# A change to a kernel

A Trainium2 kernel in raw Bass. Each change is traced through the code before it is run; then its result is given, and at the end why.

## The inputs

From the reference program:

~~~python
D_MODEL = 1024
BATCH = 1
SEQ = 512
DEPTH = 1
CHUNK = 64
N_LEFT_CHUNKS = 8
BAND = (N_LEFT_CHUNKS + 1) * CHUNK
A_HEADS = 8
A_HEAD_DIM = 64
A_WIDTH = A_HEADS * A_HEAD_DIM
REL_CLIP = 256
B_HEADS = 8
B_HEAD_DIM = 64
B_WIDTH = B_HEADS * B_HEAD_DIM
IDX_HEADS = 8
IDX_DIM = 32
TOPK_MAX = 256
Q_BLOCK = 128
ROPE_THETA = 500000.0
ROT_DIM_B = B_HEAD_DIM // 4
ROT_DIM_IDX = IDX_DIM // 4
EPS = 1e-6
NEG = -1e30
SPLIT_SIZES = (
    A_WIDTH, A_WIDTH, A_WIDTH, A_WIDTH,
    B_WIDTH, B_HEAD_DIM, B_HEAD_DIM, B_WIDTH,
    IDX_HEADS * IDX_DIM, IDX_DIM, IDX_HEADS,
    D_MODEL, D_MODEL,
)
IN_WIDTH = sum(SPLIT_SIZES)
DEPTH_2 = 2
N_MIXERS = 2
N_A_LAYERS = (DEPTH_2 + 1) // 2
N_B_LAYERS = DEPTH_2 // 2
HG_HEADS = 6
HG_KDIM = 128
HG_VDIM = 128
HG_CHUNK = 64
HG_F = HG_HEADS * HG_KDIM
HG_V = HG_HEADS * HG_VDIM
MLA_HEADS = 6
MLA_Q_LORA = 384
MLA_KV_LORA = 256
MLA_NOPE = 128
MLA_ROPE = 64
MLA_QK = MLA_NOPE + MLA_ROPE
MLA_VDIM = 128
ROPE_THETA_2 = 10000.0
MIX_W = 768
def setup_inputs(seed=0):
    out = dict(first_inputs(seed))
    for name, value in second_inputs(seed + 1).items():
        if name != "x":
            out[name + "_2"] = value
    return out
def setup_inputs(seed=0):
    import zlib
    import numpy as np
    out = dict(_drawn_inputs(seed))
    spreads = {}
    factors = {'norm_gain': 3.452,
     'b_merge': 8.0,
     'rel_bias': 5.569,
     'mix_norm_g_2': 3.402,
     'ffn_norm_g_2': 2.84,
     'mem_norm_g_2': 8.0,
     'mem_q_norm_g_2': 8.0,
     'mem_k_norm_g_2': 8.0,
     'conv_b_2': 2.913,
     'hg_lb_logits_2': 2.902,
     'hg_out_norm_g_2': 4.622,
     'mla_qa_norm_g_2': 8.0,
     'mla_kva_norm_g_2': 8.0,
     'mla_q_norm_g_2': 8.0,
     'mla_k_norm_g_2': 8.0}
    for name, (base, spread) in spreads.items():
        noise = np.random.default_rng([zlib.crc32(name.encode()), seed]).standard_normal(out[name].shape)
        drawn = base * np.exp(spread * noise) if base else spread * noise
        out[name] = __import__('jax').numpy.asarray(drawn.astype(out[name].dtype))
    for name, factor in factors.items():
        out[name] = (out[name] * factor).astype(out[name].dtype)
    return out
~~~

## The kernel

This version passes the check below. Parts that the changes do not touch are left out, as marked.

~~~python
import itertools
from contextlib import ExitStack
import numpy as np
import concourse.bass as bass
from concourse import mybir
F32 = mybir.dt.float32
F32R = mybir.dt.float32r
I32 = mybir.dt.int32
I8 = mybir.dt.int8
ALU = mybir.AluOpType
ACT = mybir.ActivationFunctionType
P = 128
TOK = 512
NT = TOK // P
D = 1024
KD = D // P
# ... lines 17 to 22 left out
DH = 64
# ... lines 24 to 26 left out
MEM = 256
HG = 6
LEVELS = [64, 32, 16, 8, 4, 2, 1]
MLH = 6
FF = 22
RING = 4
# ... lines 33 to 45 left out
        self.slabs, self.banks, self.kts, self.empties = slabs, banks, kts, empties
        self.done = slabs[-1] + 1
    def bank(self, t=0):
        return PLACE[self.banks[t]]
def plan_stream():
    jobs, emptied, place, before, n, u, at_ = {}, [], [], [], 0, 0, 0
# ... lines 52 to 57 left out
        for _ in range(nbank):
# ... lines 59 to 128 left out
JOBS, EMPTIED, PLACE, BEFORE, NSLAB = plan_stream()
# ... lines 130 to 136 left out
    for group, names, parts, m, nt in (("mk", [f"mk{l}{k}" for l in range(2) for k in range(2)], 1, 2, MEM // P),
                                       ("qm0", ["qm00", "qm01"], 1, 2, NT), ("hoa", ["ho0", "ho1", "ho2"], 1, 1, NT),
                                       ("hob", ["ho3", "ho4"], 1, 1, NT), ("hoc", ["ho5"], 1, 1, NT),
                                       ("cq", ["cq"], 3, 1, NT), ("ckv", ["ckv"], 2, 1, NT),
                                       ("qm1", ["qm10", "qm11"], 1, 2, NT), ("qn", [f"qn{h}" for h in range(MLH)], 2, 1, NT),
                                       ("kn", [f"kn{h}" for h in range(MLH)], 1, 1, NT)):
# ... lines 143 to 161 left out
def build(nc, stream, xt_in, memt_in, pars, convp, consts, rope_tabs, toep, masks8, resets, cz_in, pos_in, out):
    with ExitStack() as ctx:
# ... lines 164 to 176 left out
        WL = at("WL", [P, SPLIT, SLAB], 72, F32R)
        CONST = at("CONST", [P, 7, P], 80)
        IDENT, ONES, BONES, ROTB, ROTI, ROTM, CHB = (CONST[:, i, :] for i in range(7))
# ... lines 180 to 183 left out
        SB = at("SB", [P, 2, TOK], 90)
        PB = at("PB", [P, 3, TOK], 94)
        PT = at("PT", [P, 2, TOK], 100)
        SQ = at("SQ", [P, 2, TOK], 104)
        RS = at("RS", [P, TOK], 108)
        TMP = at("TMP", [P, 2, TOK], 110)
# ... lines 190 to 230 left out
        HK, HQ = HKQ[:, 0:HG, :], HKQ[:, HG:2 * HG, :]
        HV = at("HV", [P, NT, HG * P], A0 + 44)
# ... lines 233 to 237 left out
        QX = at("QX", [P, TOK], A0 + 76)
# ... lines 239 to 241 left out
        GH = at("GH", [P, FF, TOK], A0 + 0, F32R)
# ... lines 243 to 262 left out
        YLM = at("YLM", [P, 2, TOK], A0 + 68, F32R)
# ... lines 264 to 269 left out
        SC = [bank(f"SC{i}") for i in range(2)]
        TB = bank("TB")
        OB = bank("OB")
        DB = [DBS[:, i, :] for i in range(4)] + [TB[:, :]]
        RB = [TB, OB]
        RH = [RS, SB[:, 1, :]]
        LOGIT = (SC[0], SC[1], TB, OB)
        RELU = (SB[:, 0, :], SB[:, 1, :], PB[:, 0, :], PB[:, 1, :])
        SUMS_AT = {"mk": (SC[0], 0), "qm0": (SC[0], 16), "hoa": (TB, 16), "hob": (TB, 32), "hoc": (TB, 40),
# ... lines 279 to 293 left out
        raw_in = [sem(f"raw_in{i}") for i in range(RING)]
        hi_done = sem("hi_done")
        lo_done = sem("lo_done")
        slab_used = sem("slab_used")
# ... lines 298 to 312 left out
        hs_rb = sem("hs_rb")
# ... lines 314 to 346 left out
        hs_done = sem("hs_done")
# ... lines 348 to 354 left out
        lv_cp = sem("lv_cp")
# ... lines 356 to 380 left out
        PROB = (PB[:, 0, :], PB[:, 1, :], PB[:, 2, :], RS[:, :])
# ... lines 382 to 434 left out
        segments, g = {}, 0
# ... lines 436 to 448 left out
        def _(sp):
# ... lines 450 to 457 left out
            with sp.Fori(1, NSLAB // RING) as it:
                for j in range(RING):
                    sp.wait_ge(lo_done, it * RING + (j - RING + 1))
# ... lines 461 to 467 left out
        def _(pool):
            def low(j, n):
                s = j % SPLIT
                pool.wait_ge(hi_done, n + 1)
                nc.gpsimd.tensor_tensor(WL[:, s, :], RAW[:, j, :], WH[:, s, :].bitcast(F32),
                                        ALU.subtract).then_inc(lo_done, 1)
            def lows(first, end):
                a, b = -(-first // RING), end // RING
                for n in range(first, a * RING):
                    low(n % RING, n)
                with pool.Fori(a, b) as it:
                    for j in range(RING):
                        low(j, it * RING + j)
                for n in range(b * RING, end):
                    low(n % RING, n)
            s0 = JOBS["hg0"].slabs[0]
            lows(0, JOBS["za7"].done + SPLIT)
            lows(JOBS["za7"].done + SPLIT, s0)
            pool.wait_ge(decays_ready, 1)
            pool.wait_ge(exp_done, segments["m0"][-1][1]["g"] + 1)
            for h in range(HG):
                b = HB[:, h, :]
                for l in range(8):
# ... lines 491 to 498 left out
                        ev = e.rearrange("p (n s m) -> p n s m", s=2, m=m)
                        ref = bv[:, :, 0, m - 1:m].broadcast_to([P, TOK // (2 * m), m])
                        nc.gpsimd.tensor_tensor(ev[:, :, 1, :], bv[:, :, 1, :], ref, ALU.subtract)
                        nc.gpsimd.tensor_tensor(ev[:, :, 0, :], ref, bv[:, :, 0, :], ALU.subtract).then_inc(lv_e, 1)
                    else:
# ... lines 504 to 513 stand in the diff
        def _(pe):
            mm = nc.tensor.matmul
            def wait_empty(u):
                if BEFORE[u] is not None:
                    who, c = EMPTIED[BEFORE[u]]
                    pe.wait_ge(act_emptied if who == "act" else dve_emptied, c)
            def feature_job(*args, **kw):
                for _ in feature_tiles(*args, **kw):
                    pass
            def feature_tiles(name, hi, lo, n=TOK, xready=None, inputs=None):
                job = JOBS[name]
                u = job.banks[0]
                wait_empty(u)
                o = DB[job.bank()][:, 0:n]
                for k in range(job.kts):
                    sl = job.slabs[k // 8]
                    s, c = sl % SPLIT, slice(P * (k % 8), P * (k % 8) + P)
                    if k % 8 == 0:
                        pe.wait_ge(lo_done, sl + 1)
                    if xready is not None:
                        pe.wait_ge(xl_done, xready + k + 1)
                    if inputs is not None:
                        pe.wait_ge(*inputs(k))
                    mm(o, WH[:, s, c], hi(k), start=(k == 0), stop=False)
                    mm(o, WH[:, s, c], lo(k), start=False, stop=False)
                    last = mm(o, WL[:, s, c], hi(k), start=False, stop=(k == job.kts - 1))
                    if k % 8 == 7 or k == job.kts - 1:
                        last.then_inc(slab_used, 1)
                    yield
            def packed_job(name, operands):
                for _ in packed_tiles(name, operands):
                    pass
            def packed_tiles(name, operands):
# ... lines 547 to 550 left out
                for a, (hi, lo) in enumerate(operands):
                    wait_empty(job.banks[a])
                    o = DB[job.bank(a)][:, :]
                    for k in range(job.kts):
# ... lines 555 to 558 left out
                        last = mm(o, WL[:, s, c], hi(k), start=False, stop=(k == job.kts - 1))
                    if a == len(operands) - 1:
                        last.then_inc(slab_used, 1)
# ... lines 562 to 565 left out
            def token_tiles(name, hi, lo, n, tiles=NT, xready=None):
                job = JOBS[name]
                per = job.kts // len(job.slabs)
                for j, sl in enumerate(job.slabs):
                    pe.wait_ge(lo_done, sl + 1)
                    s = sl % SPLIT
                    for kk in range(per):
                        k = j * per + kk
                        if xready is not None:
                            pe.wait_ge(xl_done, xready + k + 1)
                        for t in range(tiles):
                            if k == 0:
                                wait_empty(job.banks[t])
                            o = DB[job.bank(t)][:, 0:n]
                            c, ts = slice(n * kk, n * kk + n), slice(P * t, P * t + P)
                            mm(o, hi(k)[:, ts], WH[:, s, c], start=(k == 0), stop=False)
                            mm(o, lo(k)[:, ts], WH[:, s, c], start=False, stop=False)
                            last = mm(o, hi(k)[:, ts], WL[:, s, c], start=False, stop=(k == job.kts - 1))
                        if kk == per - 1:
                            last.then_inc(slab_used, 1)
                        yield
            def xh(k):
                return XH[:, k, :]
            def xl(k):
                return XL[:, k, :]
            def sum_cols(o, sq, mat, start=True, stop=True, step=None):
                m, nt = mat.shape[-1], sq.shape[-1] // P
                for t in range(nt):
                    c = t * (step or m)
                    last = mm(o[:, c:c + m], sq[:, P * t:P * t + P], mat, start=start and t == 0,
                              stop=stop and t == nt - 1)
                return last
            def spread(o, src):
                for t in range(src.shape[-1] // P):
                    last = mm(o[:, P * t:P * t + P], src[:, P * t:P * t + P], IDENT, start=True, stop=True)
                return last
            def norm_sum(q, n=TOK):
                pe.wait_ge(acc_done, ACC[q] + (KD - 1 if q in SQB else 1))
                if q == 3:
                    sum_cols(SC[0][:, 4:8], TMP[:, 1, 0:n], ONES[:, 0:1]).then_inc(ss_done, 1)
                else:
                    sum_cols(SC[0], PB[:, 0 if q in SQB else 2, 0:n], ONES[:, 0:1]).then_inc(ss_done, 1)
            def norm_spread(q, n=TOK):
                pe.wait_ge(rs_ready, q + 1)
                if q == 3:
# ... lines 611 to 617 stand in the diff
                for k in range(n + 3):
                    if k < n:
                        pair = seg[k]
                        if pair[0]["scored"] > 0:
                            pe.wait_ge(bm_done, pair[0]["scored"])
                        for a in range(len(pair[0]["qk"])):
                            for s in pair:
# ... lines 625 to 631 stand in the diff
                        pe.wait_ge(pt_done, pair[0]["g"] // 2 + 1)
                        if pair[0]["first"] and pair[1]["left"]:
                            pe.wait_ge(o_out, pair[1]["left"])
                        nv = len(pair[0]["v"])
                        _, pt = flipped(pair[0])
                        for t in range(nv):
                            for e, s in enumerate(pair):
                                last = mm(s["o"], s["v"][t], pt[:, e, P * t:P * t + P], start=(t == 0), stop=(t == nv - 1))
                        last.then_inc(pv_done, 1)
                    if 2 <= k < n + 2:
                        pair = seg[k - 2]
                        if pair[0]["g"]:
                            pe.wait_ge(pt_done, pair[0]["g"] // 2)
                        tb, _ = flipped(pair[0])
                        for e, s in enumerate(pair):
                            pe.wait_ge(nrm_done, s["g"] + 1)
                            for t in range(s["w"] // P):
                                last = nc.tensor.transpose(tb[:, e, P * t:P * t + P], PROB[s["g"] % 4][:, P * t:P * t + P], IDENT)
                        last.then_inc(tr_done, 1)
            def rotate(r, mat, src, ready):
# ... lines 652 to 654 left out
                mm(RB[r % 2 if r < 8 else 0][:, :], mat, src, start=True, stop=True).then_inc(rot_done, 1)
            def emptied(name, by=act_emptied):
                return by, EMPTIED[JOBS[name].banks[-1]][1]
            def head_sum(group, a, part=0):
                q0, names, m, nt = GROUPS[group]
                bank_, c0 = SUMS_AT[group]
                idxs = HEADS[names[a]][1]
                c = c0 + m * nt * a
                o, idx = bank_[:, c:c + m * nt], idxs[part]
                mat = BONES[:, 0:P:DH] if m == 2 else ONES[:, 0:1]
                sq = (TMP[:, int(names[a][2]) % 2, :] if group[:2] == "ho" else square_at(idx))[:, 0:P * nt]
                pe.wait_ge(hs_sq, idx + 1)
                if group == "qn":
                    o = bank_[:, c0 + 8 * (a // 2) + (a % 2) * (part == 0):c0 + 8 * (a // 2) + 8]
                    mat = BONES[:, 0:P:DH] if part else mat
                    sum_cols(o, sq, mat, part == 0 and a == 0, part == 1 and a == MLH - 2, 2).then_inc(hs_ss, 1)
                else:
                    sum_cols(o, sq, mat, part == 0, part == len(idxs) - 1).then_inc(hs_ss, 1)
# ... lines 673 to 683 stand in the diff
            norm_spread(0)
            feature_job("vbiw", xh, xl, xready=0)
            feature_job("iq0", xh, xl)
            pe.wait_ge(*emptied("vbiw"))
            for t in range(NT):
                last = nc.tensor.transpose(TB[:, 128 * t:128 * t + 72], SQ[0:72, 1, P * t:P * t + P], IDENT[0:72, 0:72])
            last.then_inc(vb_turned, 1)
            for k in ("iq1", "ik", "kb"):
                feature_job(k, xh, xl)
            pe.wait_ge(tabs_in, 16 * 6)
            pe.wait_ge(vb_turned, 2)
            rotate(0, ROTI, IQ[:, 0, :], emptied("iq0"))
            rotate(1, ROTI, IQ[:, 1, :], emptied("iq1"))
            feature_job("qa0", xh, xl)
            rotate(2, ROTI, IK[:, :], emptied("ik"))
            rotate(3, ROTB, KBT[:, :], emptied("kb"))
            feature_job("qa1", xh, xl)
# ... lines 701 to 703 left out
            for i in range(1, NT):
                for four in range(IDXH // 4):
                    if n:
                        pe.wait_ge(irelu_done, n)
                    for h in range(4):
                        r = slice(IDXD * h, IDXD * h + IDXD)
                        mm(LOGIT[h][:, 0:P * (i + 1)], IQ[r, four, P * i:P * i + P], IK[r, 0:P * (i + 1)],
                           start=True, stop=True).then_inc(ilog_done, 1)
                        n += 1
                    feature_job(fill[n // 4 - 1], xh, xl)
            token_job("va", xh, xl, 512)
            for g in ("qb", "ga", "gb"):
                for k in range(4):
                    feature_job(f"{g}{k}", xh, xl)
                    if g == "gb":
                        rotate(4 + k, ROTB, QB[:, k, :], emptied(f"qb{k}"))
# ... lines 720 to 726 stand in the diff
                if k == 0:
                    pe.wait_ge(o_out, 8)
                packed_job(f"pab{k}", [(lambda j: YAH[:, j, :], lambda j: YAL[:, j, :]),
                                       (lambda j: YBH[:, j, :], lambda j: YBL[:, j, :])])
            pe.drain().then_inc(arena_free, 1)
            for k in range(KD):
                feature_job(f"o1_{k}", lambda j: MH[:, j, :], lambda j: ML[:, j, :],
                            inputs=(lambda j: (zb_used, j + 1)) if k == 0 else None)
                if k == 0:
                    norm_sum(1, MEM)
                if k == 2:
                    norm_spread(1, MEM)
            def memory_halves(l):
                return lambda j: MXH[:, j, MEM * l:MEM * l + MEM], lambda j: MXL[:, j, MEM * l:MEM * l + MEM]
            for k in range(2):
                feature_job(f"mk0{k}", *memory_halves(0), n=MEM, xready=XLB[1])
            norm_sum(2)
            norm_sum(3)
            token_job("mv0", *memory_halves(0), MEM, tiles=2)
            for k in range(2):
                feature_job(f"mk1{k}", *memory_halves(1), n=MEM, xready=XLB[1] + KD)
            pe.wait_ge(std_done, 4)
            for a in range(2):
                head_sum("mk", a)
            token_job("mv1", *memory_halves(1), MEM, tiles=2)
# ... lines 752 to 754 left out
            feature_job("qm00", xh, xl, inputs=lambda j: emptied(f"o1_{j}", dve_emptied))
            for a in range(2, 4):
                head_sum("mk", a)
            feature_job("qm01", xh, xl)
            for k in range(HG):
                feature_job(f"hf{k}", xh, xl)
                if k == 0:
                    for a in range(4):
                        head_spread(f"mk{a // 2}{a % 2}")
                if k == 1:
                    for a in range(2):
                        head_sum("qm0", a)
                if k == 3:
                    for a in range(2):
                        head_spread(f"qm0{a}")
# ... lines 770 to 776 stand in the diff
                for l in range(10):
                    if h and l == 6:
                        if h == 4:
                            pe.wait_ge(hs_std, HEADS["ho2"][0] + 1)
                        head_sum(*(("hoa", h - 1) if h <= 3 else ("hob", h - 4)))
                    if (h, l) in SPREAD_AT:
                        a = SPREAD_AT.index((h, l))
                        if a:
                            pe.wait_ge(hs_done, HEADS[f"ho{a - 1}"][0] + 1)
                        head_spread(f"ho{a}", DB[1])
                    if n >= 2:
                        pe.wait_ge(lv_cp, n - 1)
                    o = SC[n % 2]
                    pe.wait_ge(lv_w, n + 1)
                    for t in range(NT):
                        c = slice(P * t, P * t + P)
                        if l < 7:
                            later = PB[:, n % 3, c].rearrange("p (n s m) -> p n s m", s=2, m=LEVELS[l])[:, :, 1, :]
                            last = mm(o[:, DH * t:DH * t + DH], PB[:, n % 3, c], later, start=True, stop=True)
                        elif l == 7:
                            last = mm(o[:, c], HK[:, h, c], HQ[:, h, c], start=True, stop=True)
                    if l == 8:
                        for a, (j, i) in enumerate(((0, 1), (1, 2), (2, 3))):
                            mm(o[:, P * a:P * a + P], KX[:, P * j:P * j + P], QX[:, P * i:P * i + P], start=True, stop=True)
                        last = mm(o[:, 3 * P:4 * P], KX2[:, 0, :], QX[:, 2 * P:3 * P], start=True, stop=True)
                    if l == 9:
                        mm(o[:, 0:P], KX2[:, 1, :], QX[:, 3 * P:4 * P], start=True, stop=True)
                        last = mm(o[:, P:2 * P], KX2[:, 2, :], QX[:, 3 * P:4 * P], start=True, stop=True)
                    last.then_inc(lv_mm, 1)
                    n += 1
                    if l == 0:
                        gate = feature_tiles(f"hg{h}", xh, xl)
                    for _ in range(GATE_AT.count(l)):
# ... lines 810 to 825 stand in the diff
            first, second = (feature_tiles(f"wo0{k}", lambda j: YH[:, WO0[j], :],
                                           lambda j: YL[:, YLSLOT[WO0[j]], :] if WO0[j] < HG else YLM[:, WO0[j] - HG, :],
                                           inputs=output_ready) for k in range(2))
            for _ in range(2):
                next(first)
            head_spread("ho3", DB[2])
            head_spread("ho4", DB[3])
            for _ in range(3):
# ... lines 834 to 836 left out
            for _ in range(5):
                next(second)
            head_spread("ho5", SC[0])
            for _ in itertools.chain(first, second):
                pass
            def tail(l, hi, lo, ni, inputs, jobs=range(KD)):
                for k in jobs:
                    feature_job(f"wo{l}{k}", hi, lo, inputs=inputs if k == 0 else None)
                feature_job(f"ua{l}_0", xh, xl, inputs=lambda j: emptied(f"wo{l}{j}", dve_emptied))
                norm_sum(ni)
                for k, _ in enumerate(feature_tiles(f"ub{l}_0", xh, xl)):
                    if k == 3:
                        norm_spread(ni)
                feature_job(f"ua{l}_1", xh, xl)
                feature_job(f"ub{l}_1", xh, xl)
                ja = JOBS[f"ua{l}_0"]
                s0, u0 = ja.slabs[0], ja.banks[0]
                d0 = EMPTIED[u0 - 4][1]
                with pe.Fori(1, FF // 2) as it:
                    for j in range(4):
                        pe.wait_ge(dve_emptied, it * 4 + (d0 + j))
                        pe.wait_ge(lo_done, it * 4 + (s0 + j + 1))
                        s = (s0 + j) % SPLIT
                        for k in range(KD):
# ... lines 861 to 864 left out
                            last = mm(o, WL[:, s, c], xh(k), start=False, stop=(k == KD - 1))
                        last.then_inc(slab_used, 1)
                jd = JOBS[f"dn{l}0"]
                s0, u0 = jd.slabs[0], jd.banks[0]
                d0 = EMPTIED[BEFORE[u0]][1]
                with pe.Fori(0, KD // 4) as it:
                    for j in range(4):
                        pe.wait_ge(dve_emptied, it * 4 + (d0 + j))
                        o = DB[j][:, :]
                        for k in range(FF):
# ... lines 875 to 882 left out
                            last = mm(o, WL[:, s, c], GH[:, k, :], start=False, stop=(k == FF - 1))
                            if k % 8 == 7 or k == FF - 1:
                                last.then_inc(slab_used, 1)
# ... lines 886 to 940 left out
            sum_cols(SC[0][:, 72:76], PB[:, 2, :], BONES[:, 0:1]).then_inc(kpe_ss, 1)
# ... lines 942 to 970 left out
        def _(act):
            A = nc.scalar.activation
            split_next = [0]
            def high(n, turn=0, turns=0):
                if n >= SPLIT:
                    act.wait_ge(slab_used, turn * turns + (n - SPLIT + 1))
                act.wait_ge(raw_in[n % RING], turn * (16 * turns // RING) + 16 * (n // RING + 1))
                A(WH[:, n % SPLIT, :], RAW[:, n % RING, :], ACT.Copy).then_inc(hi_done, 1)
# ... lines 979 to 982 left out
            def job_ready(name):
                split_past(name)
                act.wait_ge(slab_used, JOBS[name].done)
# ... lines 986 to 988 left out
            def norm_squares(ni, src, ready, n=TOK, tiles=range(KD)):
                for k in tiles:
# ... lines 991 to 993 left out
                    A(SQ[:, k % 2, 0:n] if k else PB[:, 0, 0:n], src(k), ACT.Square).then_inc(sq_done, 1)
            def norm_std(ni, n=TOK):
# ... lines 996 to 1002 left out
                A(NR[:, 0:n // P, 0], SC[0][:, 0:n // P], ACT.Sqrt, scale=1.0 / D, bias=col("eps")).then_inc(std_done, 1)
# ... lines 1004 to 1020 left out
            def head_square(idx, src, n=TOK):
# ... lines 1022 to 1027 left out
                A(square_at(idx)[:, 0:n], src, ACT.Square).then_inc(hs_sq, 1)
            def group_std(group, scale, eps):
# ... lines 1030 to 1035 left out
                bank_, c = SUMS_AT[group]
# ... lines 1037 to 1039 left out
            def attention(seg, after=None, ending=None):
                n = len(seg)
                for k in range(n + 1):
                    if k == n and ending is not None:
                        ending()
                    if k < n:
                        for s in seg[k]:
                            g = s["g"]
                            act.wait_ge(bm_done, g + 1)
                            if g >= 4:
                                act.wait_ge(tr_done, g // 2 - 1)
                            A(PROB[g % 4][:, 0:s["w"]], SHIFT[g % 4][:, 0:s["w"]], ACT.Exp, scale=-1.0,
                              bias=ST[:, g % 4:g % 4 + 1], accum_out=ST[:, 8 + g % 4:9 + g % 4]).then_inc(exp_done, 1)
                            if after is not None:
                                after(s)
                    if k >= 1:
                        s = seg[k - 1][0]
                        act.wait_ge(tr_done, s["g"] // 2 + 1)
                        if s["g"]:
                            act.wait_ge(pv_done, s["g"] // 2)
                        tb, pt = flipped(s)
                        A(pt, tb, ACT.Copy).then_inc(pt_done, 1)
# ... lines 1062 to 1109 left out
            def next_bias(s):
                done, at_ = divmod(s["g"] // 2 - 5, 4)
# ... lines 1112 to 1118 left out
            act.wait_ge(pv_done, segments["ab"][-1][0]["g"] // 2 + 1)
            for a in range(2):
                act.dma_start(MRAW[a][:, :, :], memt_in[:, 4 * a:4 * a + 4, :]).then_inc(mem_in, 16)
            for k in range(KD):
# ... lines 1123 to 1131 left out
                A(PB[:, 1, MEM * (k % 2):MEM * (k % 2) + MEM] if k else PB[:, 0, 0:MEM], memory(k), ACT.Square).then_inc(sq_done, 1)
            act.wait_ge(arena_free, 1)
            act.wait_ge(lb_done, 1)
            for k in range(KD):
                for a in range(3 * k, min(3 * k + 3, 2 * KD)):
                    l, j = a // KD, a % KD
                    A(MXH[:, j, MEM * l:MEM * l + MEM], memory(j), ACT.Identity, scale=col(f"mem{l}", j)).then_inc(xh_done, 1)
# ... lines 1139 to 1150 left out
            def memory_squares(l):
                for k in range(2):
                    act.wait_ge(dve_emptied, EMPTIED[JOBS[f"mk{l}{k}"].banks[0]][1])
# ... lines 1154 to 1166 left out
            group_std("mk", 1.0 / DH, 0)
# ... lines 1168 to 1170 left out
            for k in range(HG):
# ... lines 1172 to 1178 left out
            for k in range(HG):
                act.wait_ge(act_emptied, EMPTIED[JOBS[f"hf{k}"].banks[0]][1])
                A(HB[:, k, :], HB[:, k, :], ACT.Ln, scale=LBC[:, 30 + k:31 + k], bias=LBC[:, 24 + k:25 + k]).then_inc(hf_ln, 1)
            for k in range(HG):
                split_past(f"hq{k}")
                act.wait_ge(rscaled, HG + k + 1)
                A(HQ[:, k, :], DB[JOBS[f"hq{k}"].bank()], ACT.Silu).then_inc(act_emptied, 1)
            def values(k):
                for t in range(NT):
                    A(HV[:, t, 384 * k:384 * k + 384], DB[JOBS[f"hv{k}"].bank(t)][:, 0:384], ACT.Identity,
# ... lines 1189 to 1200 stand in the diff
                values(1)
                act.wait_ge(act_emptied, EMPTIED[JOBS["hv1"].banks[-1]][1])
                act.wait_ge(lv_e, 1)
                A(EX[0][:, :], SB[:, 0, :], ACT.Exp).then_inc(lv_x, 1)
            attention(segments["m0"], next_slab, values_and_first_level)
            def head_out(h):
                act.wait_ge(ho_mm, h + 1)
                A(HQ[:, h, :], OB[:, :], ACT.Copy).then_inc(ho_out, 1)
                act.wait_ge(ho_out, h + 1)
                square(h, HQ[:, h, :])
            def square(use, src):
                if use >= 2:
                    act.wait_ge(hs_ss, HEADS[f"ho{use - 2}"][1][0] + 1)
                A(TMP[:, use % 2, :], src, ACT.Square).then_inc(hs_sq, 1)
            def output_high(h, bank_):
                act.wait_ge(out_made, h + 1)
                A(YH[:, h, :], bank_, ACT.Copy).then_inc(yh_made, 1)
            def gate_tanh(h):
                act.wait_ge(rscaled, 2 * HG + h + 1)
                A(HGT[:, h, :], DB[JOBS[f"hg{h}"].bank()], ACT.Tanh, scale=0.5).then_inc(hg_tanh, 1)
            for h in range(HG):
# ... lines 1222 to 1253 left out
            def tail(l, ni):
# ... lines 1255 to 1259 left out
                s0, u0, base = ja.slabs[0], ja.banks[0], FF * l
# ... lines 1261 to 1273 left out
                s0 = JOBS[f"dn{l}0"].slabs[0]
# ... lines 1275 to 1338 left out
        def _(dve):
            V = nc.vector
            chain = [0]
            def link(ins):
                chain[0] += 1
                ins.then_inc(dve_chain, 1)
                dve.wait_ge(dve_chain, chain[0])
# ... lines 1346 to 1357 left out
            def norm(ni, srcs, halfway=None):
# ... lines 1359 to 1366 left out
                for a in range(len(srcs) + 1):
                    if a == KD and halfway is not None:
                        halfway()
                    if a < len(srcs):
                        src, gain, _ = srcs[a]
                        if base + a >= 2:
                            dve.wait_ge(xl_done, base + a - 1)
                        V.scalar_tensor_tensor(TMP[:, a % 2, 0:n], src, gain, SC[1][:, 0:n], ALU.mult, ALU.mult).then_inc(xt_done, 1)
# ... lines 1375 to 1381 left out
            def split_out(hi, lo, src, signal=None):
                link(V.tensor_copy(hi, src))
                last = V.tensor_tensor(lo, src, hi.bitcast(F32), ALU.subtract)
                if signal is None:
                    link(last)
                else:
                    last.then_inc(signal, 1)
# ... lines 1389 to 1395 left out
            def late_low(k, dk, b, gain, sums=((SC[1], SQ),)):
# ... lines 1397 to 1401 left out
                for bank_, sq in sums:
                    last = V.tensor_tensor(bank_[:, :], bank_[:, :], sq[:, b % 2, :], ALU.add)
                last.then_inc(squared, 1)
            def group_roots(group):
                g, names, m, nt = GROUPS[group]
# ... lines 1407 to 1409 left out
            def head_copy(group, a, dst=None):
                g, names, m, nt = GROUPS[group]
                q = HEADS[names[a]][0]
                if dst is None:
                    dst = RH[q % 2]
                    if q >= 2:
                        dve.wait_ge(hs_rb, q - 1)
                w = m * nt
                c = slice(w * a, w * a + w)
                if group == "qn":
                    c = slice(8 * (a // 2) + a % 2, 8 * (a // 2) + 8, 2)
                V.tensor_copy(dst[:, 0:P * nt].rearrange("p (t n) -> p t n", n=P // m),
                              HR[:, g % 2, c, :].broadcast_to([P, w, P // m])).then_inc(hs_bc, 1)
# ... lines 1423 to 1428 stand in the diff
                p, src = s["grp"], s["bank"][:, :]
                if s["kind"] in "ab":
                    gate, hi, lo = (GA, YAH, YAL) if s["kind"] == "a" else (GB, YBH, YBL)
                    t = p
                    link(V.tensor_tensor(TMP[:, 0, :], src, gate[:, p, :], ALU.mult))
                    src = TMP[:, 0, :]
                    yield
                else:
                    hi, lo, t = {"m0": (YH, YL, 6 + p), "m1": (YH1, YL1, 6 + p), "l": (YH1, YL1, p)}[s["kind"]]
                link(V.tensor_copy(hi[:, t, :], src))
                yield
                low = YLM[:, p, :] if s["kind"] == "m0" else lo[:, t, :]
                V.tensor_tensor(low, src, hi[:, t, :].bitcast(F32), ALU.subtract).then_inc(o_out, 1)
                if src is not s["bank"]:
                    dve.wait_ge(o_out, s["group"] + 1)
            def attention(seg, beside=None, keep=False):
                n, leaving = len(seg), []
                def normalise(pair):
                    for s in pair:
                        g = s["g"]
                        dve.wait_ge(exp_done, g + 1)
                        V.reciprocal(ST[:, 16 + g % 4:17 + g % 4], ST[:, 8 + g % 4:9 + g % 4]).then_inc(sums_done, 1)
                    for s in pair:
                        g, p = s["g"], PROB[s["g"] % 4][:, 0:s["w"]]
                        dve.wait_ge(sums_done, g + 1)
                        V.tensor_scalar(p, p, ST[:, 16 + g % 4:17 + g % 4], None, ALU.mult).then_inc(nrm_done, 1)
                for k in range(n + 4):
                    for _ in range(4 if beside is not None and k >= 2 else 0):
                        next(beside, None)
                    if 2 <= k < n + 2:
                        normalise(seg[k - 2])
                    if k < n:
                        for s in seg[k]:
                            g = s["g"]
                            if s["kind"] == "a" and s["first"]:
                                dve.wait_ge(toep_in[s["grp"] % 2], 16 * (1 + s["grp"] // 2))
                            dve.wait_ge(qk_done, g + 1)
                            if g >= 4:
                                dve.wait_ge(exp_done, g - 3)
                            V.tensor_tensor_reduce(out=SHIFT[g % 4][:, 0:s["w"]], in0=s["score"][:, 0:s["w"]], in1=s["bias"],
                                                   scale=-1.0, scalar=3.0e38, op0=ALU.add, op1=ALU.min,
                                                   accum_out=ST[:, g % 4:g % 4 + 1]).then_inc(bm_done, 1)
                    if k >= 4:
                        leaving += [group_out(s) for s in seg[k - 4] if s["last"]]
                    while leaving and seg[0][0]["kind"][0] == "m" and next(leaving[0], "left") != "left":
                        pass
                    for _ in range(6 if seg[0][0]["kind"] == "l" else 2):
                        if leaving and next(leaving[0], "left") == "left":
                            leaving.pop(0)
                for group in () if keep else leaving:
                    for _ in group:
                        pass
                dve.wait_ge(tr_done, seg[-1][0]["g"] // 2 + 1)
                return itertools.chain(*leaving)
# ... lines 1483 to 1534 left out
            for k in range(KD):
                j = JOBS[f"pab{k}"]
                dve.wait_ge(slab_used, j.done)
# ... lines 1538 to 1549 left out
            for k in range(KD):
                j = JOBS[f"o1_{k}"]
                dve.wait_ge(slab_used, j.done)
# ... lines 1553 to 1571 left out
            V.tensor_copy(TMP[:, 1, :], OB[:, :]).then_inc(acc_done, 1)
            def memory_keys(l):
                for k in range(2):
                    j = JOBS[f"mk{l}{k}"]
                    dve.wait_ge(slab_used, j.done)
                    V.tensor_tensor(MKT[l][:, k, :], DB[j.bank()][:, 0:MEM], ROOTM[:, :], ALU.mult).then_inc(dve_emptied, 1)
# ... lines 1578 to 1581 left out
            link(V.tensor_tensor(ST[:, 4:8], SC[0][:, 4:8], ST[:, 20:24], ALU.mult))
# ... lines 1583 to 1586 left out
            for src, dst in ((24, RS), (20, TMP[:, 0, :])):
                V.tensor_copy(dst[:, 0:TOK].rearrange("p (t n) -> p t n", n=P),
                              ST[:, src:src + 4].rearrange("p (t o) -> p t o", o=1).broadcast_to([P, NT, P])).then_inc(rs_ready, 1)
# ... lines 1590 to 1592 left out
            link(V.tensor_copy(ROOT2[:, :], SC[1][:, :]))
            dve.wait_ge(rs_spread, 4)
            for k in range(KD):
                link(V.tensor_tensor(X[:, k, :], X[:, k, :], OB[:, :], ALU.mult))
            def root_scaled(name):
                dve.wait_ge(slab_used, JOBS[name].done)
                b = DB[JOBS[name].bank()]
                V.tensor_tensor(b, b, ROOT2[:, :], ALU.mult).then_inc(rscaled, 1)
            for k in range(2):
# ... lines 1602 to 1613 stand in the diff
            for k in (1, 2):
                root_scaled(f"hf{k}")
            group_roots("qm0")
            for k in range(2):
                head_copy("qm0", k)
            root_scaled("hf3")
            for k in range(2):
                r = head_root(f"qm0{k}")
                V.scalar_tensor_tensor(QM[:, k, :], QM[:, k, :], col("mq0"), r, ALU.mult, ALU.mult).then_inc(hs_done, 1)
            for k in (4, 5):
                root_scaled(f"hf{k}")
# ... lines 1625 to 1631 stand in the diff
            link(V.tensor_copy(MSK[:, :], MSKI[:, :]))
# ... lines 1633 to 1638 stand in the diff
                V.scalar_tensor_tensor(HGT[:, h, :], HGT[:, h, :], 1.0, DB[JOBS[f"hg{h}"].bank()], ALU.add, ALU.mult
                                       ).then_inc(dve_emptied, 1)
            def output_made(h, bank_):
                dve.wait_ge(hs_rb, HEADS[f"ho{h}"][0] + 1)
                link(V.scalar_tensor_tensor(bank_, HQ[:, h, :], LBC[:, 0:1], bank_, ALU.mult, ALU.mult))
                dve.wait_ge(dve_emptied, EMPTIED[JOBS[f"hg{h}"].banks[0]][1])
                V.tensor_tensor(bank_, bank_, HGT[:, h, :], ALU.mult).then_inc(out_made, 1)
            def output_low(h, bank_):
                dve.wait_ge(yh_made, h + 1)
                V.tensor_tensor(YL[:, YLSLOT[h], :], bank_, YH[:, h, :].bitcast(F32), ALU.subtract).then_inc(hs_done, 1)
            for h in range(HG):
# ... lines 1650 to 1672 left out
                def place(l):
                    n = 10 * h + l
                    dve.wait_ge(lv_mm, n + 1)
                    if n:
                        dve.wait_ge(lv_cp, n)
# ... lines 1678 to 1682 left out
                    if l < 7:
                        m = LEVELS[l]
                        V.copy_predicated(PT[:, h % 2, :].rearrange("p (t n s m) -> p t n s m", t=NT, s=2, m=m)[:, :, :, 1, :],
                                          MSK[:, DH * l:DH * l + DH].rearrange("p (t n m) -> p t n m", t=1, m=m
                                                                               ).broadcast_to([P, NT, DH // m, m]),
                                          s[:, 0:DH * NT].rearrange("p (t n m) -> p t n m", t=NT, m=m)).then_inc(lv_cp, 1)
                    elif l == 7:
                        V.copy_predicated(PT[:, h % 2, :].rearrange("p (t n) -> p t n", t=NT),
                                          MSK[:, DH * 7:].rearrange("p (t n) -> p t n", t=1).broadcast_to([P, NT, P]),
                                          s[:, :].rearrange("p (t n) -> p t n", t=NT)).then_inc(lv_cp, 1)
                    else:
                        a, b_ = (0, 4) if l == 8 else (4, 6)
                        V.tensor_copy(AX[:, a:b_, :].rearrange("p t n -> p (t n)"), s[:, 0:P * (b_ - a)]).then_inc(lv_cp, 1)
                for t in range(10):
                    if 1 <= t <= 8:
                        weigh(t - 1)
                    if h == 0 and t == 2:
                        dve.wait_ge(pv_done, segments["m0"][-1][0]["g"] // 2 + 1)
# ... lines 1701 to 1734 left out
            def tail(l, ni, gain):
                link(V.memset(SC[1][:, :], 0.0))
                for k in range(KD):
                    j = JOBS[f"wo{l}{k}"]
                    dve.wait_ge(slab_used, j.done)
# ... lines 1740 to 1742 left out
                V.tensor_copy(PB[:, 2, :], SC[1][:, :]).then_inc(acc_done, 1)
# ... lines 1744 to 1747 left out
                s0, u0, base, c0 = ja.slabs[0], ja.banks[0], FF * l, chain[0]
                d0 = EMPTIED[u0][1]
                V.drain().then_inc(cv_g, 2)
                with dve.Fori(0, FF // 2) as it:
                    for jj in range(2):
                        pair = it * 2 + (base + jj)
                        for e, dst in ((0, SB), (1, PB)):
                            j = 2 * jj + e
                            dve.wait_ge(slab_used, it * 4 + (s0 + j + 1))
# ... lines 1757 to 1776 left out
                s0, u0 = jd.slabs[0], jd.banks[0]
                if l == 0:
                    link(V.memset(SC[1][:, :], 0.0))
                with dve.Fori(0, KD // 4) as it:
                    for j in range(4):
                        dve.wait_ge(slab_used, it * 12 + (s0 + 3 * j + 3))
# ... lines 1783 to 1790 left out
            V.tensor_copy(PB[:, 2, :], SC[1][:, :]).then_inc(acc_done, 1)
# ... lines 1792 to 1794 left out
            def scaled_out(name, dst):
                dve.wait_ge(slab_used, JOBS[name].done)
# ... lines 1797 to 1873 left out
def host_layout(inputs):
# ... lines 1875 to 1878 left out
    qa, ka, va, ga, qb, kb, vb, gb, iq, ik, iw, za, zb = (w_in[:, o[i]:o[i + 1]] for i in range(13))
# ... lines 1880 to 1890 left out
    def token(name, w):
        t, slabs = tiles(w), JOBS[name].slabs
# ... lines 1893 to 2022 left out
~~~

## The check

Each version is built for the chip and then run in the instruction-level simulator with its race detector on. The run must end, and the outputs must be finite and agree with the reference within bounds. A version can fail by a data race, a semaphore race, a deadlock, NaN or inf, wrong values, a read of memory that it has not written, or a refusal by the build. The simulator fills memory that was never written with NaN and refuses most reads of bytes that still belong to an earlier tile. The race detector takes semaphore waits and drains, with what follows from them, as order. Queue order serves between TensorE's matmuls and transposes, except in the row-tile case below; on another engine it does not order a compute instruction's write after an earlier compute instruction's read, whatever the distance. It also counts as data races, when nothing orders them, two engines on one PSUM bank and 32-partition quadrant, reads included; two matmuls from different row tiles of one tiling mode into one bank and quadrant; and two Pool instructions in which different Q7 cores both read or both write the same 16 partitions, the cores being counted from each operand's start partition. A wait on an engine's compute instruction covers its earlier compute instructions. Most reads of SBUF or PSUM bytes last written under another tensor's name are refused, padding included.

## Change 1, to the kernel above

~~~diff
--- before.py
+++ after.py
@@ -504,10 +504,10 @@
                         bv = b.rearrange("p (n m) -> p n m", m=P)
                         nc.gpsimd.tensor_tensor(e.rearrange("p (n m) -> p n m", m=P),
                                                 bv[:, :, P - 1:P].broadcast_to([P, NT, P]), bv, ALU.subtract).then_inc(lv_e, 1)
-                    if l == 1:
-                        low((s0 + h + (h > 0)) % RING, s0 + h + (h > 0))
-                    if h == 0 and l == 4:
-                        low((s0 + 1) % RING, s0 + 1)
+                    if h == 0 and l == 1:
+                        low(s0 % RING, s0)
+                    if l == 7:
+                        low((s0 + h + 1) % RING, s0 + h + 1)
             lows(s0 + 7, JOBS["uv1"].done + SPLIT)
             lows(JOBS["uv1"].done + SPLIT, NSLAB)
         @block.tensor
@@ -611,7 +611,7 @@
                     spread(OB, TMP[:, 0, 0:n]).then_inc(rs_spread, 1)
                 else:
                     spread(SC[1], RS[:, 0:n]).then_inc(rs_spread, 1)
-            def attention(seg, banks_read, beside=None, pieces=1):
+            def attention(seg, banks_read, beside=None, pieces=lambda k: 2 * (k >= 2)):
                 n = len(seg)
                 for wait in banks_read:
                     pe.wait_ge(*wait)
@@ -625,7 +625,7 @@
                                 last = mm(s["score"][:, 0:s["w"]], *s["qk"][a], start=(a == 0), stop=(a == len(s["qk"]) - 1))
                                 if a == len(s["qk"]) - 1:
                                     last.then_inc(qk_done, 1)
-                    for _ in range(pieces if beside is not None and k >= 2 else 0):
+                    for _ in range(pieces(k) if beside is not None else 0):
                         next(beside, None)
                     if k >= 3:
                         pair = seg[k - 3]
@@ -673,11 +673,14 @@
             def head_spread(name, bank_=None):
                 q = HEADS[name][0]
                 pe.wait_ge(hs_bc, q + 1)
-                if q >= 2 and name[:2] != "ho":
+                if q >= 4 and name[:2] != "ho":
                     pe.wait_ge(hs_done, q - 1)
                 group = name[:2] if name[:2] in GROUPS else name[:3] if name[:3] in GROUPS else name
                 n = TOK if group[:2] == "ho" else P * GROUPS[group][3]
                 src = HB[:, int(name[2]), :] if group[:2] == "ho" else RH[q % 2]
+                if group == "mk":
+                    c = slice(MEM * (q % 2), MEM * (q % 2) + MEM)
+                    bank_, src = (SC[1], OB)[q // 2][:, c], RH[q // 2][:, c]
                 spread(bank_ if bank_ is not None else (SC[1], OB)[q % 2], src[:, 0:n]).then_inc(hs_rb, 1)
             pe.wait_ge(consts_in, 16 * 2)
             norm_sum(0)
@@ -720,7 +723,7 @@
             pe.wait_ge(roped, 8)
             pe.wait_ge(irelu_done, n)
             pe.wait_ge(*emptied("va"))
-            attention(segments["ab"], [emptied("gb3")], itertools.chain(*(feature_tiles(f"za{k}", xh, xl) for k in range(KD))), 2)
+            attention(segments["ab"], [emptied("gb3")], itertools.chain(*(feature_tiles(f"za{k}", xh, xl) for k in range(KD))))
             assert JOBS["zb0"].bank() != 3
             for k in range(KD):
                 feature_job(f"zb{k}", xh, xl)
@@ -770,7 +773,8 @@
             for k in range(HG):
                 feature_job(f"hq{k}", xh, xl)
             pe.wait_ge(hs_done, HEADS["qm01"][0] + 1)
-            attention(segments["m0"], [], itertools.chain(*(token_tiles(f"hv{k}", xh, xl, 384) for k in range(2))), 2)
+            attention(segments["m0"], [], itertools.chain(*(token_tiles(f"hv{k}", xh, xl, 384) for k in range(2))),
+                      lambda k: (0, 2, 2, 2, 2, 2, 2, 2, 1, 1, 0)[k])
             n = 0
             pe.wait_ge(*emptied("hv1"))
             for h in range(HG):
@@ -810,16 +814,20 @@
                         next(gate)
                     if l == 8:
                         next(gate, None)
-                pe.wait_ge(lv_cp, n)
+                pe.wait_ge(lv_cp, n - 2)
                 if h:
                     pe.wait_ge(ho_out, h)
                 else:
                     pe.wait_ge(o_out, 10)
                 slot = {(0, 1): 0, (1, 2): 1, (2, 3): 2, (0, 2): 3, (1, 3): 4, (0, 3): 5}
                 for i in range(NT):
-                    for j in range(i + 1):
+                    for j in range(i, -1, -1):
+                        if (j, i) == (0, 1):
+                            pe.wait_ge(lv_cp, n - 1)
+                        if (j, i) == (1, 3):
+                            pe.wait_ge(lv_cp, n)
                         a = PT[:, h % 2, P * i:P * i + P] if j == i else AX[:, slot[j, i], :]
-                        last = mm(OB[:, P * i:P * i + P], HV[:, j, P * h:P * h + P], a, start=(j == 0), stop=(j == i))
+                        last = mm(OB[:, P * i:P * i + P], HV[:, j, P * h:P * h + P], a, start=(j == i), stop=(j == 0))
                 last.then_inc(ho_mm, 1)
             def output_ready(j):
                 return (hs_done, HEADS[f"ho{WO0[j]}"][0] + 1) if WO0[j] < HG else (o_out, WO0[j] + 3)
@@ -1189,12 +1197,12 @@
                       scale=ST[:, 24 + t:25 + t]).then_inc(act_emptied, 1)
             def next_slab(s):
                 k = s["g"] // 2 - segments["m0"][0][0]["g"] // 2
-                if s["g"] % 2 and k >= 2:
-                    while split_next[0] <= JOBS["hv0"].slabs[0] + k + (k == 7):
+                if s["g"] % 2 and k >= 1:
+                    while split_next[0] <= JOBS["hv0"].slabs[0] + k + 1:
                         high(split_next[0])
                         split_next[0] += 1
-                if s["g"] % 2 and k == 5:
-                    job_ready("hv0")
+                if s["g"] % 2 and k == 4:
+                    act.wait_ge(slab_used, JOBS["hv0"].done)
                     values(0)
             def values_and_first_level():
                 act.wait_ge(slab_used, JOBS["hv1"].done)
@@ -1423,6 +1431,8 @@
             def head_root(name, n=TOK):
                 q = HEADS[name][0]
                 dve.wait_ge(hs_rb, q + 1)
+                if name[:2] == "mk":
+                    return (SC[1], OB)[q // 2][:, MEM * (q % 2):MEM * (q % 2) + MEM]
                 return (SC[1], OB)[q % 2][:, 0:n]
             def group_out(s):
                 dve.wait_ge(pv_done, s["g"] // 2 + 1)
@@ -1602,12 +1612,10 @@
                 dve.wait_ge(slab_used, JOBS[f"qm0{k}"].done)
                 V.tensor_tensor(QM[:, k, :], DB[JOBS[f"qm0{k}"].bank()], ROOT2[:, :], ALU.mult).then_inc(dve_emptied, 1)
             group_roots("mk")
-            head_copy("mk", 0)
-            head_copy("mk", 1)
+            for a in range(4):
+                head_copy("mk", a, RH[a // 2][:, MEM * (a % 2):MEM * (a % 2) + MEM])
             root_scaled("hf0")
             for a in range(4):
-                if 1 <= a < 3:
-                    head_copy("mk", a + 1)
                 l, k = a // 2, a % 2
                 r = head_root(f"mk{l}{k}", MEM)
                 V.scalar_tensor_tensor(MKT[l][:, k, :], MKT[l][:, k, :], col(f"mk{l}"), r, ALU.mult, ALU.mult).then_inc(hs_done, 1)
@@ -1625,7 +1633,8 @@
             dve.wait_ge(hg_in, 32)
             dve.wait_ge(lb_done, 1)
             for k in range(HG):
-                root_scaled(f"hq{k}")
+                if k % 2 == 0:
+                    root_scaled(f"hq{k // 2}")
                 dve.wait_ge(hf_ln, k + 1)
                 link(V.tensor_scalar(HK[:, k, :], HK[:, k, :], LBC[:, 18 + k:19 + k], None, ALU.mult))
                 link(V.tensor_tensor_scan(HB[:, k, :], RESET[:, :], HB[:, k, :], 0.0, ALU.mult, ALU.add))
@@ -1633,6 +1642,8 @@
             link(V.memset(PT[:, 1, :], 0.0))
             link(V.tensor_scalar(LBC[:, 0:1], col("onorm"), 0.5, None, ALU.mult))
             V.drain().then_inc(decays_ready, 1)
+            for k in range(3, HG):
+                root_scaled(f"hq{k}")
             memory_out = attention(segments["m0"], keep=True)
             def gate(h):
                 dve.wait_ge(hg_tanh, h + 1)
~~~

### Trace

**Step 1. The hunks, in order.**
- Pool level loop: `low` for the gate slabs moves from `l == 1`/`l == 4` to `h == 0, l == 1` and `l == 7`. Touches `WL`, `hi_done`, `lo_done`.
- PE `attention`: `pieces` becomes a function of k.
- PE `head_spread`: the `hs_done` wait now starts at q >= 4. The mk group uses halves of `SC[1]`, `OB` and of `RH` (`RS`, `SB[:, 1]`).
- The "ab" call loses its `2`, and the "m0" call gets a tuple of eleven counts.
- PE head output: `lv_cp` waits are staged, j runs downward, and start/stop move with it. Touches `OB`, `PT`, `AX`.
- ACT `next_slab`: splits begin at k = 1, and `values(0)` moves from k = 5 to k = 4.
- DVE `head_root`: returns the halves for mk.
- DVE mk section: four `head_copy` calls up front, into halves.
- DVE: `root_scaled("hq…")` is spread out, three in the loop and three after `decays_ready`. Touches `rscaled`.

**Step 2. Pool slabs.** The old order was s0, s0+1 (h=0), s0+2 (h=1), up to s0+6 (h=5). The new order is s0 at h=0 l=1, then s0+1 at h=0 l=7, s0+2 at h=1 l=7, and s0+6 at h=5 l=7. It is the same sequence, and `lows(s0 + 7, …)` continues it. PE needs slab s0+h for gate h, and Pool emits it by the end of its head h-1, so PE head h does not wait on a later Pool head. The ACT highs inside the head loop are left out. The printed order is consistent.

**Step 3. Pieces.** The default `2 * (k >= 2)` equals the old 2 from k = 2 on for "ab". The segment "m0" uses a tuple of 11, which fits n + 3 with n = 8. Its sum is 0+14+1+1+0 = 16, which matches two jobs of 8 k-tiles. With 384 columns two k-tiles fit a 1024-wide slab, so hv0 has 4 slabs and hv1 has 4, and all pieces are consumed by k = 9.

**Step 4. ACT against PE in m0.** Could `values(0)` at k = 4 hang? PE gives hv0 its eight tiles at k = 1, 2, 3, 4. The slabs come from `next_slab`: k=1 splits to +2, k=2 to +3, k=4 to +5, k=7 to +8. The last equals the old k=7 bound. ACT reaches k = 4's `after` once exp of pair 4 has run, which needs `tr_done` for pair 2. PE transposes that pair at its k = 4, after the pieces; those pieces need slab +3, already split at ACT k = 2. PE's first hv1 tile at k = 5 waits for banks that `values(0)` empties, and ACT needs nothing of PE k = 5 to get there. `act.wait_ge(slab_used, JOBS["hv0"].done)` guards the read. No cycle shows. The exact value of SPLIT is left out.

**Step 5. Head output order.** At the end of head h, n = 10(h+1). `lv_cp >= n - 2` covers levels 0 to 7, hence all of `PT`. The i = 0 product uses PT alone. At (0, 1), slot 0 is written by l = 8, and `lv_cp >= n - 1` is waited for first. Slots 1, 2 and 3 also come from l = 8 (0..4). Slots 4 and 5, for (1, 3) and (0, 3), come from l = 9, and (1, 3) is met first with j falling 3, 2, 1, 0, where n is waited for. Each group opens at j == i and ends at j == 0. A later start clears the bits of a finished group only, which the Trainium skill's PSUM page allows, since data stays. The sums merely change order.

**Step 6. `hq` scaling.** `rscaled` increments run hf0..hf5, then hq0 at k=0, hq1 at k=2, hq2 at k=4, then hq3..hq5: numbers 7 to 12 in job order, as ACT's wait on `HG + k + 1` for hq expects. Does DVE wait on something that waits on it? `hf_ln` comes from ACT before its hq loop. PE's later hq banks wait for ACT Silu of earlier ones, which needs only earlier `rscaled` values. `decays_ready` now precedes hq3, and Pool still waits for the last m0 exp, which follows ACT's Silus. This is orderly.

**Step 7. `RH` halves.** Mk entries have q = 0..3. The copies write `RS[0:256]`, `RS[256:512]`, `SB1[0:256]`, `SB1[256:512]`, each 256 wide because nt = 2. None is reused within mk, so the missing `hs_rb` wait is harmless there. qm00 (q=4) rewrites RH[0] after `hs_rb >= 3`, and its readers q0 and q1 need only 2. qm01 (q=5) rewrites RH[1] after 4, and its readers q2 and q3 are covered. The SBUF side closes.

**Step 8. PSUM halves.** What orders PE against DVE inside one bank? PE, after hf0, runs:
- q=0: `wait_ge(hs_bc, 1)`, spread into `SC[1][:, 0:256]`, hs_rb → 1.
- q=1: `wait_ge(hs_bc, 2)`, spread into `SC[1][:, 256:512]`, hs_rb → 2.
- q=2: `OB[:, 0:256]`, hs_rb → 3.
- q=3: `OB[:, 256:512]`, hs_rb → 4.

With `if q >= 4`, no `hs_done` wait occurs in these four. All four `hs_bc` increments come from copies DVE issues before `root_scaled("hf0")`, so they order nothing against the later reads.

DVE a=0 calls `head_root("mk00", MEM)`: `dve.wait_ge(hs_rb, q + 1)` is hs_rb >= 1, then `scalar_tensor_tensor` reads `SC[1][:, 0:256]`. At that point PE's two q=1 matmuls into `SC[1]` may still be running. Nothing makes them precede the read, since DVE waits for 1 and not 2. Nothing makes them follow it either, since PE does not wait on `hs_done`.

**Step 9. Does the disjointness of columns save it?** `SC` entries are made by `bank(f"SC{i}")` and used 512 fp32 wide, so both halves lie in one 2 KiB bank. Both accesses cover all 128 partitions, hence every quadrant. The Trainium skill's PSUM page says that a TensorE write and a VectorE read of one bank and quadrant collide even at disjoint columns. The check counts it too. The old form sent q=1 to `OB`, and gated q=2 on `hs_done >= 1` before it touched `SC[1]` again. The same fault returns with `OB`: DVE a=2 waits for hs_rb >= 3 while q=3 writes the other half.

**Step 10. Re-entry by qm0.** q=4 into `SC[1]` waits for hs_done >= 3, and q=5 into `OB` for >= 4, so all earlier mk reads are complete. Only the in-group pairs are open.

**Step 11. Weighing.** Slab order, m0 schedule, head output and hq scaling hold on the printed lines. The q=1 spread against the a=0 read is unordered on every schedule, and a detector working from semaphore order should report it. The values would likely remain correct in the simulator, so a bank-conflict race is the expected first failure.

Verdict before the run: it fails with a data race (chance of passing: 5 in 100).

### Result

The version failed with a data race.

~~~text
PsumBankConflict: PSUM bank conflict (core 0): DVE READ(SC1) and the earlier PE WRITE(SC1) both use PSUM bank 5, partitions 0-31, and nothing orders them: the earlier instruction is PE instruction #2188 and engine DVE is only synchronized with PE instructions through #2186.
Prior Instruction I-3095 :  PE Matmult out=[dt.float32@SC1_set+384:[[512, 128], [1, 128]]] in=[dt.float32@CONST_55_set:[[896, 128], [1, 128]], dt.float32@RS_64_set+384:[[512, 128], [1, 128]]] start_tensor_calc=True stop_tensor_calc=True tile_size=(128, 128) tile_position=(0, 0)  update:S[hs_rb]++1
Current Instruction I-10444 : DVE TensorScalarPtr wait:S[hs_rb]>=1 out=[dt.float32@MKT0_101_set:[[512, 128], [1, 256]]] in=[dt.float32@MKT0_101_set:[[512, 128], [1, 256]], dt.float32@PAR_57_set+82:[[116, 128], [1, 1]], dt.float32@SC1_set:[[512, 128], [1, 256]]] op0=AluOpType.mult reverse0=False op1=AluOpType.mult reverse1=False apply_transpose=False is_tensor_scalar_addr=False is_scalar_tensor_tensor=True is_tensor_tensor_scan=False negate_second_output=False  update:S[hs_done]++1
~~~

## Trying a fix

Step 8 found this: DVE's wait `hs_rb` >= 1 covers PE through #2186, while #2188, the q=1 write at `SC1`+384, is unordered in bank 5. `head_root` must wait for both halves: 2 for `SC[1]`, 4 for `OB`, where the same slip follows.

~~~diff
--- before.py
+++ after.py
@@ -1431,5 +1431,5 @@
             def head_root(name, n=TOK):
                 q = HEADS[name][0]
-                dve.wait_ge(hs_rb, q + 1)
+                dve.wait_ge(hs_rb, q + 1 + (name[:2] == "mk" and q % 2 == 0))
                 if name[:2] == "mk":
                     return (SC[1], OB)[q // 2][:, MEM * (q % 2):MEM * (q % 2) + MEM]
~~~

The mk waits become 2, 2, 4 and 4, so each bank is fully written before DVE reads it. All four `hs_bc` increments precede the reads and PE needs no `hs_done` for these spreads, so no cycle arises. The next writes, q=4 and q=5, already wait for `hs_done` 3 and 4. The remaining risk is a hidden fault in left-out lines, such as an older user of the upper half of `SB[:, 1]`, or in the rescheduled heads. Chance of passing: 84 in 100.

The patched version passed the check.

The run confirms that the longer waits close the `SC[1]` race and leave no other failure in this check; the patched version was not run on a chip. The patch cures the fault: DVE reads a bank only after both of its writes, and gives up only the overlap of the first read with the second spread. The same line mends `OB`. The other hunks passed along with it, but no run tested them alone.

## Why change 1 failed

The rule that decides the case is on the Trainium skill's PSUM page: two engines' accesses to one bank and 32-partition quadrant need an order, even at disjoint columns. Before the change the first two mk spreads went to different banks, and the in-group `hs_done` waits held PE back before it reused one.

A chip can be harmed too: the page gives `PSUM_COLLISION`, status 1004, and mostly wrong read data when the two overlap. That was not run.

The trace in hindsight. The forecast was right, and by the real cause. Step 8 decided it, with step 9 supplying the bank rule; both hold. Step 2's clause that Pool emits slab s0+h by the end of its head h-1 does not fit h = 0, whose slab Pool makes inside its head 0 at `l == 1`; the conclusion, that PE head h waits on no later Pool head, does not depend on it. The recount agrees with steps 3, 6 and 10: pieces sum to 16, `rscaled` for hq runs 7 to 12, and q=4 and q=5 wait for `hs_done` 3 and 4.

The message shows `SC[1]` as a tensor of 512 columns in one bank. It does not reach the second gap named in step 9, q=3 in `OB` against the a=2 read; in the patched version that read waits for 4. The patch leaves the other hunks as they were, and the pass supports the conclusions of steps 2 to 6 in the simulator. Steps 2 and 4 leaned on left-out lines, for the ACT highs in the head loop, for SPLIT and for the bank plan.

To carry over. When a change packs two results of one engine into column halves of a PSUM bank, check that the other engine's read of one half is ordered against the write of the other half in the same quadrants. Either the read waits for that write, as in the patch, or the write waits for the read; a wait for its own half alone does not order the two when the other half is written later.
